# A change to a kernel

A Trainium2 kernel in raw Bass. Each change is traced through the code before it is run; then its result is given, and at the end why.

## The inputs

From the reference program:

~~~python
D_MODEL = 1024
BATCH = 1
SEQ = 512
DEPTH = 1
DEC_BATCH = 8
DEC_SEQ = 8
PAST_LEN = 1024
PAGE_SIZE = 128
C_CONV = 512
CONV_K = 31
N_HEADS = 8
N_KV = 2
HEAD_DIM = 64
HPG = N_HEADS // N_KV
CMP_BLOCK = 32
CMP_STRIDE = 16
CMP_RATIO = CMP_BLOCK // CMP_STRIDE
SEL_BLOCK = 64
N_SEL = 16
WINDOW = 512
Q_BLOCK = 128
ROPE_THETA = 10000.0
FORCE_BONUS = 1000.0
NEG_INF = -1e30
N_GROUPS = 4
EXP_PER_GROUP = 8
N_EXPERTS = N_GROUPS * EXP_PER_GROUP
TOP_K_IN_GROUP = 2
D_EXPERT = 128
EPS = 1e-6
KV_W = N_KV * HEAD_DIM
IN_SPLITS = (2 * C_CONV, N_HEADS * HEAD_DIM, KV_W, KV_W, KV_W, KV_W, KV_W, KV_W, 3 * N_HEADS, 2 * D_MODEL)
IN_COLS = sum(IN_SPLITS)
kernel_name = 'hybrid_conformer_nsa_hmoe_step'
~~~

The reference program's inputs, by name, type and shape:

~~~text
x_prompt: float32 [1, 512, 1024]
x_sample: float32 [8, 8, 1024]
cache_k_cmp: float32 [1, 80, 128, 2, 64]
cache_v_cmp: float32 [1, 80, 128, 2, 64]
cache_k_sel: float32 [1, 80, 128, 2, 64]
cache_v_sel: float32 [1, 80, 128, 2, 64]
state_k_win: float32 [1, 8, 512, 2, 64]
state_v_win: float32 [1, 8, 512, 2, 64]
state_conv: float32 [1, 8, 30, 512]
page_table: int32 [8, 8]
g_mix: float32 [1, 1024]
w_in: float32 [1, 1024, 4376]
w_dw: float32 [1, 31, 512]
b_dw: float32 [1, 512]
conv_norm_g: float32 [1, 512]
conv_norm_b: float32 [1, 512]
w_conv_out: float32 [1, 512, 1024]
w_ck1: float32 [1, 32, 64, 64]
b_ck1: float32 [1, 64]
w_ck2: float32 [1, 64, 64]
w_cv1: float32 [1, 32, 64, 64]
b_cv1: float32 [1, 64]
w_cv2: float32 [1, 64, 64]
w_nsa_out: float32 [1, 512, 1024]
w_o: float32 [1, 1024, 1024]
g_ffn: float32 [1, 1024]
w_rg: float32 [1, 1024, 4]
b_rg: float32 [1, 4]
w_re: float32 [1, 1024, 32]
b_re: float32 [1, 32]
w_gate: float32 [1, 32, 1024, 128]
w_up: float32 [1, 32, 1024, 128]
w_down: float32 [1, 32, 128, 1024]
g_final: float32 [1024]
~~~

## The kernel

This version passes the check below. Parts that the changes do not touch are left out, as marked.

~~~python
from contextlib import ExitStack
import numpy as np
import concourse.bass as bass
from concourse import mybir
F32 = mybir.dt.float32
# ... lines 6 to 11 stand in the diff
P = 128
D = 1024
KD = D // P
SEQ, DB, DS = 512, 8, 8
NS_TOK = DB * DS
T = SEQ + NS_TOK
NT = (T + P - 1) // P
TS = [min(P, T - P * i) for i in range(NT)]
QT = SEQ // P
C = 512
CC = C // P
TAPS = 31
PAD = TAPS - 1
HD = 64
NKV = 2
# ... lines 27 to 33 left out
WB = WIN // P
# ... lines 35 to 39 left out
STR_P = SEQ // 16
STR = STR_S + STR_P
NE = 32
NG = 4
EPG = 8
NR = NG + NE
F = 128
EPS = 1e-6
NEG = -1e30
U0, Q0, KV0, NG0, MG0, NCOL = 0, 1024, 1536, 2304, 2328, 4376
KVN = MG0 - KV0
# ... lines 51 to 68 left out
JOB = {name: n for n, name in enumerate(ORDER)}
# ... lines 70 to 80 left out
J_OUT = len(ORDER)
LATE = [("wo", 0), ("wo", 1), ("n2", 0), ("wo", 2), ("lg", 0), ("n2", 1), ("wo", 3), ("lg", 1), ("n2", 2), ("wo", 4), ("lg", 2), ("n2", 3),
        ("lg", 3), ("n2", 4), ("lg", 4)]
JOB.update({name: J_OUT + 2 * KD + n for n, name in enumerate(LATE)})
J_POS = J_OUT + 2 * KD + len(LATE)
J_INV = J_POS + 1
J_MOE = J_INV + 1
BR = 64
N_OVER = (2 * T - 1) // BR + 1
NBLK = NE + N_OVER
NPAIR = NBLK // 2
NUSUAL = NE // 2 + 3
MAX_OVER = 2 * T // BR
NOWHERE = 65536.0
def build(nc, a):
    o = a["outs"]
    with ExitStack() as ctx:
        def sem(name):
            return ctx.enter_context(nc.semaphore(name))
# ... lines 100 to 102 left out
        def slot(j):
            return ps[:, home_of(j)[0], :]
# ... lines 105 to 121 left out
        def take(eng, *jobs, it=None, per=0):
            highest(eng, filled, [want(j, it, per, 1) for j in jobs])
        def result_of(eng, *jobs, it=None, per=0):
            highest(eng, emptied, [want(j, it, per, 1) for j in jobs])
        def fill(ins, j):
            ins.then_inc(filled[home_of(j)[0]], 1)
        def give(ins, j):
            ins.then_inc(emptied[home_of(j)[0]], 1)
        PAIRS = DB // 2
        class Steps:
            def __init__(self, eng, s):
                self.eng, self.s, self.n, self.base = eng, s, 0, None
            def do(self, ins):
                self.n += 1
                ins.then_inc(self.s, 1)
                self.sync()
            def mark(self, ins):
                self.n += 1
                ins.then_inc(self.s, 1)
            def sync(self):
                v = self.n if self.base is None else self.base + self.n
                self.eng.wait_ge(self.s, v)
# ... lines 144 to 175 left out
        onesC = sb("onesC", [P, P])
# ... lines 177 to 195 left out
        slots_of = sb("slots_of", [P, 2, NPAIR], I32)
# ... lines 197 to 199 left out
        def cut(at, *shape, parts=P, base=None):
            base = arena[:, :] if base is None else base
            n = 1
            for x in shape:
                n *= x
            v = base[0:parts, at:at + n]
            if len(shape) == 2:
                v = v.rearrange("p (a b) -> p a b", b=shape[1])
            if len(shape) == 3:
                v = v.rearrange("p (a b c) -> p a b c", b=shape[1], c=shape[2])
            if len(shape) == 4:
                v = v.rearrange("p (a b c d) -> p a b c d", b=shape[1], c=shape[2], d=shape[3])
            return v
        k1, k2 = keep1[:, :], keep2[:, :]
        mg_flat = mgT[:, :, :].rearrange("p a b -> p (a b)")
# ... lines 215 to 231 left out
        XT = cut(0, NKV, KD, STR, base=mg_flat)
# ... lines 233 to 244 left out
        Pc = [cut(3584 + 256 * s, QT * NKV, STR_P) for s in range(2)]
# ... lines 246 to 268 left out
        sq = cut(0, CC, T, base=h_flat)
        wco = cut(0, CC, D, base=k1)
        wno = [cut(1024 * c, D, base=k2) for c in range(3)] + [cut(12700, D)]
        gfin = cut(3072, D, base=k2)
        mt = cut(11072, 2, T)
# ... lines 274 to 285 stand in the diff
        tri = cut(7910, P, base=mg_flat)
        cv_flat = cv[:, :, :].rearrange("p a b -> p (a b)")
        ye = [cut(1024 * s, D, base=cv_flat) for s in range(2)]
        sil = [cut(2048 + P * s, P, base=cv_flat) for s in range(2)]
        xe = [cut(1024 * s, D, base=k2) for s in range(3)] + [cut(0, D, base=oT_flat)]
# ... lines 291 to 307 stand in the diff
        wgate = [w[:, 0] for w in wgu]
        wup = [w[:, 1] for w in wgu]
        s_first = sem("s_first")
        s_const = sem("s_const")
# ... lines 312 to 379 left out
        s_sub = sem("s_sub")
        s_ex = sem("s_ex")
        s_we = [sem(f"s_we{s}") for s in range(3)]
        s_wd = [sem(f"s_wd{s}") for s in range(3)]
        s_sil = sem("s_sil")
# ... lines 385 to 390 stand in the diff
        s_scat = sem("s_scat")
        s_xe = [sem(f"s_xe{s}") for s in range(4)]
        s_ye = [sem(f"s_ye{s}") for s in range(2)]
        s_got = [sem(f"s_got{i}") for i in range(NT)]
# ... lines 395 to 413 left out
        consts = [
# ... lines 415 to 428 left out
            (onesC[:, :], a["c_ones"]),
# ... lines 430 to 432 left out
        idx_loads = [(pidx[n * 64:(n + 1) * 64, r:r + 1], pt[2 * r + n, :].unsqueeze(1).to_broadcast([NPG, 8]).unsqueeze(2)) for n in range(2) for r in range(DB // 2)]
# ... lines 434 to 469 left out
        def _(sp):
            for i in range(QT):
                sp.dma_start(h[:, i, :], a["x_prompt"][0, i * P:(i + 1) * P, :]).then_inc(s_x, 16)
            sp.dma_start(h[0:NS_TOK, QT, :], a["x_sample"].rearrange("b t d -> (b t) d")).then_inc(s_x, 16)
# ... lines 474 to 545 left out
            sp.dma_start(h[0:NS_TOK, QT, :], a["x_sample"].rearrange("b t d -> (b t) d")).then_inc(s_x, 16)
            take(sp, J_OUT - 1)
            sp.dma_start(wo, a["w_o"][0].rearrange("(k p) n -> p k n", p=P)).then_inc(s_wo, 16)
            sp.dma_start(gfin, a["g_final"].rearrange("(o n) -> o n", o=1).to_broadcast([P, D])).then_inc(s_gfin, 16)
            sp.wait_ge(s_merged, KD)
            with nc.allow_non_contiguous_dma(reason="a few columns"):
                sp.dma_start(wr[:, :, 0:NG], a["w_rg"][0].rearrange("(k p) n -> p k n", p=P)).then_inc(s_wr, 16)
            sp.dma_start(wr[:, :, NG:NR], a["w_re"][0].rearrange("(k p) n -> p k n", p=P)).then_inc(s_wr, 16)
            sp.dma_start(brow[:, 0:NG], a["b_rg"].to_broadcast([P, NG])).then_inc(s_wr, 16)
            sp.dma_start(brow[:, NG:NR], a["b_re"].to_broadcast([P, NE])).then_inc(s_wr, 16)
            sp.dma_start(tri, a["c_tri"]).then_inc(s_wr, 16)
            sp.dma_start(cidx, a["c_idx"].to_broadcast([P, N_CIDX])).then_inc(s_wr, 16)
            def pair_gates_ups(s, experts):
                for w, name in ((wgate, "w_gate"), (wup, "w_up")):
                    for at, e in experts:
                        sp.dma_start(w[s][:, at, :, :].rearrange("p e k f -> p e (k f)"), a[name][0, e].rearrange("e (p k) f -> p e (k f)", p=P)).then_inc(s_we[s], 16)
            def pair_downs(s, experts):
                for at, e in experts:
                    sp.dma_start(wdn[s][:, at, :], a["w_down"][0, e].rearrange("e f n -> f e n")).then_inc(s_wd[s], 16)
# ... lines 565 to 592 left out
            def over(p):
                n = 2 * p - NE
                used = sp.value_load(eid[0:1, n:n + 1], min_val=0, max_val=NE)
                at = [bass.ds(sp.value_load(eid[0:1, N_OVER + n + u:N_OVER + n + u + 1], min_val=0, max_val=NE - 1), 1) for u in range(2)]
# ... lines 597 to 622 left out
            with sp.If(more < NE):
                for s in range(2):
                    sp.wait_ge(s_ye[s], 16 * ((NPAIR + 1 - s) // 2))
# ... lines 626 to 628 left out
            for i in range(NT):
# ... lines 630 to 632 left out
                else:
                    sp.dma_start(o["y_sample"].rearrange("b t d -> (b t) d"), h[0:NS_TOK, i, :]).then_inc(s_out, 16)
# ... lines 635 to 639 left out
        def on(t, i):
            return slice(0, TS[i])
# ... lines 642 to 669 left out
        def _(pool):
# ... lines 671 to 679 left out
            for dst, src in idx_loads:
                with nc.allow_non_contiguous_dma(reason="a few words"):
                    pool.dma_start(dst, src).then_inc(s_idx, 16)
# ... lines 683 to 686 left out
            def rope(i):
# ... lines 688 to 692 left out
                for g in range(NKV):
# ... lines 694 to 701 left out
                    ins = nc.gpsimd.tensor_tensor(y[:, :, g, 1, :], t0, t1, ALU.add)
# ... lines 703 to 723 left out
            pool.dma_start(tok(o["k_sel_p"]), rot[:, 0:QT, 0, :]).then_inc(s_kvout, 16)
            pool.dma_start(tok(o["v_sel_p"]), kv[:, 0:QT, 3 * P:4 * P]).then_inc(s_kvout, 16)
            pool.dma_start(tok(o["k_win_p"]), rot[:, 0:QT, 1, :]).then_inc(s_kvout, 16)
            pool.dma_start(tok(o["v_win_p"]), kv[:, 0:QT, 5 * P:6 * P]).then_inc(s_kvout, 16)
            S64 = slice(0, NS_TOK)
            for name, src in (("k_cmp_s", kv[S64, QT, 0:P]), ("v_cmp_s", kv[S64, QT, P:2 * P]),
                              ("k_sel_s", rot[S64, QT, 0, :]), ("v_sel_s", kv[S64, QT, 3 * P:4 * P])):
                pool.dma_start(rows(o[name]), src).then_inc(s_kvout, 16)
            for b in range(DB):
                rb = slice(b * DS, (b + 1) * DS)
                pool.dma_start(o["k_win_s"][0, b, WIN - DS:WIN].rearrange("t g d -> t (g d)"), rot[rb, QT, 1, :]).then_inc(s_kvout, 16)
                pool.dma_start(o["v_win_s"][0, b, WIN - DS:WIN].rearrange("t g d -> t (g d)"), kv[rb, QT, 5 * P:6 * P]).then_inc(s_kvout, 16)
# ... lines 736 to 742 left out
            pool.dma_start(a["gscratch"], gates[S64, QT, :]).then_inc(s_gsw, 16)
            pool.wait_ge(s_gsw, 16)
            for b in range(DB):
                src = a["gscratch"][b * DS:(b + 1) * DS, :].rearrange("t (h r) -> h t r", r=3)
                pool.dma_start(gS[(b % 2) * 64:(b % 2) * 64 + 64, b // 2, :], src).then_inc(s_gs, 16)
# ... lines 748 to 778 left out
            def queries_of(pair):
                y, z = qbd[pair % 2], kdyn[pair % 2]
                for s in range(2):
                    for g in range(NKV):
                        src = qs[:, s, :, pair * 2 * DS:(pair + 1) * 2 * DS].rearrange("p c (b t) -> p b c t", b=2)
                        dst = y[:, s, :, g * HPG * DS:(g + 1) * HPG * DS].rearrange("p b (c t) -> p b c t", t=DS)
                        nc.gpsimd.tensor_scalar(dst, src, pmod[:, 2 + g:3 + g], None, ALU.mult).then_inc(s_qbd, 1)
# ... lines 786 to 816 left out
            pool.wait_ge(s_slots, 2)
# ... lines 818 to 842 left out
        def _(act):
            for dst, src in firsts:
                with nc.allow_non_contiguous_dma(reason="small vectors, once"):
                    act.dma_start(dst, src).then_inc(s_first, 16)
            act.wait_ge(s_x, 16 * NT)
            act.wait_ge(s_pads, 1)
            for i in range(NT):
                nc.scalar.activation(xs[on(xs, i), i, :], h[on(h, i), i, :], ACT.Square, accum_out=ss[on(ss, i), 0, i:i + 1]).then_inc(s_sq, 1)
# ... lines 851 to 854 left out
            for dst, src in consts:
                with nc.allow_non_contiguous_dma(reason="small vectors, once"):
                    act.dma_start(dst, src).then_inc(s_const, 16)
            for i in range(NT):
# ... lines 859 to 862 left out
                else:
                    half = KVN // 2
                    nc.scalar.activation(kv[0:NS_TOK, i, 0:half], slot(j)[0:NS_TOK, 0:half], ACT.Copy)
                    give(nc.scalar.activation(kv[0:NS_TOK, i, half:], slot(j)[NS_TOK:P, 512:512 + half], ACT.Copy), j)
                if i == QT - 1:
                    result_of(act, j)
                    act.dma_start(tok(o["k_cmp_p"]), kv[:, 0:QT, 0:P]).then_inc(s_kcout, 16)
                    act.dma_start(tok(o["v_cmp_p"]), kv[:, 0:QT, P:2 * P]).then_inc(s_kcout, 16)
            result_of(act, JOB["kv", QT])
            for i in range(NT):
                nc.scalar.activation(gates[on(kv, i), i, :], kv[on(kv, i), i, 6 * P:KVN], ACT.Sigmoid).then_inc(s_gates, 1)
# ... lines 874 to 888 left out
            def upper_halves(n):
                j = JOB["w1", n]
                take(act, j)
                nc.scalar.activation(upper[:, :, 0:STR_S], slot(j)[HD:P, :].rearrange("p (g n) -> p g n", g=NKV), ACT.Copy).then_inc(s_upper, 1)
                j = JOB["w1own", n]
                take(act, j)
                nc.scalar.activation(upper[:, :, STR_S:STR], slot(j)[HD:P, 0:2 * STR_P].rearrange("p (g n) -> p g n", g=NKV), ACT.Copy).then_inc(s_upper, 1)
# ... lines 896 to 930 left out
            def merge_gate(n, src):
                half = T // 2
# ... lines 933 to 952 left out
            def cmp_turned(c):
# ... lines 954 to 956 left out
                nc.scalar.activation(PcT, cbank[0:2 * STR_P, :], ACT.Copy).then_inc(s_cpt, 1)
            def probs_turned(u):
# ... lines 959 to 962 left out
                nc.scalar.activation(x.prob_t[:, 1, 0:x.width], turned[1][:, 0:x.width], ACT.Copy).then_inc(s_pt[1], 1)
            def heads_out(c):
                act.wait_ge(s_pv, (c + 1) * PER_C)
                nc.scalar.activation(oT[:, c, 0:SEQ], obank, ACT.Copy).then_inc(s_oT, 1)
# ... lines 967 to 1013 left out
            give(nc.scalar.activation(halves(rstd), tokens(j), ACT.Copy), j)
# ... lines 1015 to 1018 left out
            for c in range(CC):
                act.wait_ge(s_cn, c + 1)
                nc.scalar.activation(cv[:, c, :], cv[:, c, :], ACT.Silu, scale=cng[:, c:c + 1], bias=cnb[:, c:c + 1]).then_inc(s_silc, 1)
# ... lines 1022 to 1026 left out
            def sample_pair(pair):
# ... lines 1028 to 1042 left out
                nc.scalar.activation(PTs[:, 8:12, :].rearrange("p a b -> p (a b)"), slot(j)[:, 0:512], ACT.Copy)
                nc.scalar.activation(PTn[0:DS, 0:2, :].rearrange("p a b -> p (a b)"), slot(j)[0:DS, 512:768], ACT.Copy)
                give(nc.scalar.activation(PTn[0:NCS, 2, :], slot(j)[0:NCS, 768:896], ACT.Copy), j)
                if more:
                    cmp_turned(pair + 1)
            for pair in range(PAIRS):
                sample_pair(pair)
# ... lines 1050 to 1055 stand in the diff
            nc.scalar.activation(rt[:, 12, 0:NT], rt[:, 12, 0:NT], ACT.Exp).then_inc(s_ex, 1)
            def activate(p):
                j = J_MOE + 4 * p
                take(act, j + 1)
                if p >= 2:
                    result_of(act, j - 7)
                nc.scalar.activation(sil[p % 2], slot(j + 1)[:, 0:F], ACT.Silu).then_inc(s_sil, 1)
            def results(p):
# ... lines 1064 to 1066 left out
                for half in range(2):
                    take(act, j + 2 + half)
                    give(nc.scalar.activation(ye[p % 2][:, half * 512:(half + 1) * 512], slot(j + 2 + half)[:, 0:512], ACT.Copy), j + 2 + half)
# ... lines 1070 to 1078 left out
            with act.If(more < NE):
                experts(NUSUAL, NPAIR)
            for i in range(NT):
                act.wait_ge(s_hy, i + 1)
                nc.scalar.activation(got[0][on(h, i), i, :], h[on(h, i), i, :], ACT.Square, accum_out=ss[on(h, i), 2, i:i + 1]).then_inc(s_sq, 1)
        @block.vector
        def _(dve):
# ... lines 1086 to 1088 left out
            for i in range(NT):
                r = on(h, i)
# ... lines 1091 to 1095 left out
            def gated(c):
# ... lines 1097 to 1099 left out
                half = T // 2
# ... lines 1101 to 1125 left out
            def conv_sample(t0, t1):
# ... lines 1127 to 1129 left out
                weights = wdw[:, :, :].unsqueeze(2).to_broadcast([P, CC, DB, TAPS])
                new = cv[:, :, SEQ:T].rearrange("p c (b t) -> p c b t", t=DS)
                for t in range(t0, t1):
                    if t:
                        dve.wait_ge(s_prod, 2 * t)
                    V.tensor_tensor(cprod, aS[:, :, :, t:t + TAPS], weights, ALU.mult).then_inc(s_prod, 1)
                    dve.wait_ge(s_prod, 2 * t + 1)
                    V.tensor_reduce(new[:, :, :, t], cprod, AX.X, ALU.add).then_inc(s_prod, 1)
# ... lines 1138 to 1141 left out
            def compress_pre(n):
# ... lines 1143 to 1146 left out
                for g in range(NKV):
                    lo = slot(j)[0:HD, g * 512:(g + 1) * 512].rearrange("p (b n) -> p b n", b=DB)
# ... lines 1149 to 1169 left out
            for c in range(CC):
                at = (c // 2) * 512 + (c % 2) * 240
# ... lines 1172 to 1222 left out
            def maxima(u):
                x = unit[u]
                dve.wait_ge(s_score, u + 1)
                V.tensor_reduce(x.stat(0), x.by_branch(x.scores), AX.X, ALU.max, negate=True).then_inc(s_max, 1)
# ... lines 1227 to 1301 left out
            def selected_maxima(pair):
                j, x, v = JOB["sel", pair], imp[pair % 2], sv[pair % 2]
                take(dve, j)
                for hf in range(2):
                    sl = slot(j)[:, hf * 512:(hf + 1) * 512].rearrange("p (r b n) -> p r b n", r=4, n=16)
                    dropped = x[:, 4, hf * 8:(hf + 1) * 8].unsqueeze(1).unsqueeze(3).to_broadcast([P, 4, 8, 16])
                    ins = V.tensor_tensor(sl, sl, dropped, ALU.add)
# ... lines 1309 to 1312 left out
            def scaled(pair):
# ... lines 1314 to 1320 left out
                for lo, hi, c in ((0, PAST, 1), (PAST, PAST + WIN, 2), (CMP0 - 2 * DS, CMP0 - DS, 1), (CMP0 - DS, CMP0, 2), (CMP0, PW, 0)):
                    V.tensor_scalar(x[:, lo:hi], x[:, lo:hi], v[:, 32 + c:33 + c], None, ALU.mult).then_inc(s_scaled, 1)
            def turned_out(pair):
                j = JOB["turn", pair]
                take(dve, j)
                at = SEQ + 2 * pair * DS
                for g in range(NKV):
                    r = slice(g * HD, (g + 1) * HD)
                    src = slot(j)[r, 0:P].rearrange("p (b x) -> p b x", b=2)[:, :, g * 32:(g + 1) * 32].rearrange("p b (c t) -> p b c t", t=DS)
# ... lines 1330 to 1334 left out
            for c in range(CC):
                V.tensor_tensor(cv[:, c, :], cv[:, c, :], rstd, ALU.subtract).then_inc(s_xc, 1)
# ... lines 1337 to 1375 left out
            for m in range(KD):
# ... lines 1377 to 1383 left out
                result_of(dve, j)
                result_of(dve, j + 1)
                V.tensor_tensor(xT[:, m, :], mt[:, 0, :], mt[:, 1, :], ALU.add).then_inc(s_merged, 1)
            def scaled(i):
                dve.wait_ge(s_pow, 1 + i + 1)
                r = on(h, i)
                V.tensor_scalar(xs2[r, i, :], h[r, i, :], rs[r, 1, i:i + 1], None, ALU.mult).then_inc(s_xs, 1)
            dve.wait_ge(s_x, 16 * 2 * NT)
            def merged_out(i):
                j = JOB["wo", i]
                take(dve, j)
                if i < QT:
                    give(V.tensor_tensor(h[:, i, :], h[:, i, :], slot(j), ALU.add), j)
                else:
                    V.tensor_tensor(h[0:NS_TOK, i, 0:512], h[0:NS_TOK, i, 0:512], slot(j)[0:NS_TOK, 0:512], ALU.add)
                    give(V.tensor_tensor(h[0:NS_TOK, i, 512:], h[0:NS_TOK, i, 512:], slot(j)[NS_TOK:P, 512:], ALU.add), j)
            def normed_turned(i):
                j, n = JOB["n2", i], TS[i]
                take(dve, j)
                g = gffn[:, :].unsqueeze(2).to_broadcast([P, KD, n])
                give(V.tensor_tensor(xT[:, :, i * P:i * P + n], slot(j).rearrange("p (k c) -> p k c", c=P)[:, :, 0:n], g, ALU.mult), j)
# ... lines 1405 to 1425 stand in the diff
            for i in (2, 3):
                merged_out(i)
# ... lines 1428 to 1538 stand in the diff
                g = gffn2[:, :].unsqueeze(2).to_broadcast([P, KD, P])
                give(V.tensor_tensor(xeT[p % 2], slot(j).rearrange("p (k c) -> p k c", c=P), g, ALU.mult), j)
            def gate_up(p):
                j, s = J_MOE + 4 * p, p % 2
# ... lines 1543 to 1561 left out
            with dve.If(more < NE):
                experts(NUSUAL, NPAIR)
            dve.wait_ge(s_gfin, 16)
            def final(i):
                dve.wait_ge(s_pow, 1 + NT + i + 1)
                r = on(h, i)
                V.scalar_tensor_tensor(h[r, i, :], h[r, i, :], rs[r, 2, i:i + 1], gfin[r, :], ALU.mult, ALU.mult).then_inc(s_final, 1)
            for i in range(NT):
                r = on(h, i)
                dve.wait_ge(s_got[i], 32)
                st.do(V.scalar_tensor_tensor(h[r, i, :], got[0][r, i, :], rt[r, 15, i:i + 1], h[r, i, :], ALU.mult, ALU.add))
                V.scalar_tensor_tensor(h[r, i, :], got[1][r, i, :], rt[r, 16, i:i + 1], h[r, i, :], ALU.mult, ALU.add).then_inc(s_hy, 1)
# ... lines 1574 to 1577 left out
        def _(pe):
            mm = nc.tensor.matmul
            tr = nc.tensor.transpose
            def norm_transposes(j0, src):
# ... lines 1582 to 1599 left out
            for i in range(NT):
# ... lines 1601 to 1606 left out
                else:
                    half = KVN // 2
# ... lines 1609 to 1616 left out
            for c in range(CC):
                for half in range(2):
                    at = (c // 2) * 512 + (c % 2) * 240 + half * 120
# ... lines 1620 to 1647 left out
            def own_turned(n):
                j = JOB["own", n]
                src = (raw[0], raw_own)[n]
# ... lines 1651 to 1745 left out
            def merge_gate(n, out, k0=0, k1=KD):
                half = T // 2
# ... lines 1748 to 1792 left out
            def cmp_scores(c):
                if c:
                    pe.wait_ge(s_cpt, c)
                for qt in range(QT):
                    at = cbank[:, qt * NKV * STR_P:(qt + 1) * NKV * STR_P]
# ... lines 1798 to 1806 left out
            def cmp_values(c):
# ... lines 1808 to 1810 left out
                mm(obank, vcB[:, :], PcT, start=True, stop=False, skip_group_check=True).then_inc(s_heads, 1)
# ... lines 1812 to 1831 left out
            def keys(pair, *ns):
                for n in ns:
# ... lines 1834 to 1836 left out
                    for p in range(NPG):
                        src = kraw[n][:, p, :] if n < 2 else kwraw[:, p // WB, p % WB, :]
# ... lines 1839 to 1961 left out
            for m in range(KD):
                mc = slice(m * P, (m + 1) * P)
# ... lines 1964 to 1967 left out
            def merged_out(i):
                j = JOB["wo", i]
                claim(pe, j)
                if i < QT:
                    for lo in (0, 512):
                        for k in range(KD):
                            last = mm(slot(j)[:, lo:lo + 512], xT[:, k, i * P:(i + 1) * P], wo[:, k, lo:lo + 512], start=k == 0, stop=k == KD - 1)
                else:
                    for k in range(KD):
                        for b in range(2):
                            last = mm(slot(j)[b * NS_TOK:(b + 1) * NS_TOK, b * 512:(b + 1) * 512], xT[:, k, SEQ:T], wo[:, k, b * 512:(b + 1) * 512],
                                      start=k == 0, stop=k == KD - 1)
                fill(last, j)
            def normed_turned(i):
# ... lines 1982 to 1986 left out
                fill(last, j)
            def logits(i):
                j, n = JOB["lg", i], TS[i]
                result_of(pe, JOB["n2", i])
                pe.wait_ge(s_wr, 16 * 6)
                claim(pe, j)
                for k in range(KD):
                    last = mm(slot(j)[0:n, 0:NR], xT[:, k, i * P:i * P + n], wr[:, k, :], start=k == 0, stop=k == KD - 1)
                fill(last, j)
# ... lines 1996 to 1998 left out
            for i in range(2, NT):
                merged_out(i)
                logits(i - 2)
                normed_turned(i - 1)
# ... lines 2003 to 2022 stand in the diff
                pe.wait_ge(s_xe[p % 4], 16 * (p // 4 + 1))
                claim(pe, j)
                for k in range(KD):
                    last = tr(slot(j)[:, k * P:(k + 1) * P], xe[p % 4].rearrange("c (p k) -> c p k", k=KD)[:, :, k], ident[:, :])
                fill(last, j)
            def gates_ups(p):
# ... lines 2029 to 2031 left out
                for k in range(KD):
                    for u in range(2):
                        last = mm(slot(j + 1)[u * BR:(u + 1) * BR, 0:2 * F], xeT[p % 2][:, k, u * BR:(u + 1) * BR], wgu[p % N_WBUF][:, :, u, k, :],
                                  start=k == 0, stop=k == KD - 1)
                fill(last, j + 1)
# ... lines 2037 to 2039 left out
            def downs(p):
                j = J_MOE + 4 * p
                for half in range(2):
                    claim(pe, j + 2 + half, after=(j + 1,) if half == 0 else ())
                    if half == 0:
                        pe.wait_ge(s_wd[p % N_WBUF], loaded(p, 1))
                    for u in range(2):
                        last = mm(slot(j + 2 + half)[u * BR:(u + 1) * BR, 0:512], hidT[p % 2][:, u * BR:(u + 1) * BR],
                                  wdn[p % N_WBUF][:, u, half * 512:(half + 1) * 512], start=True, stop=True)
                    fill(last, j + 2 + half)
# ... lines 2050 to 2117 left out
def kernel(**inputs):
# ... lines 2119 to 2127 left out
    args["gscratch"] = nc.dram_tensor("gscratch", (NS_TOK, 3 * NH), F32).ap()
# ... lines 2129 to 2132 left out
~~~

## The check

Each version is built for the chip and then run in the instruction-level simulator with its race detector on. The run must end, and the outputs must be finite and agree with the reference within bounds. A version can fail by a data race, a semaphore race, a deadlock, NaN or inf, wrong values, a read of memory that it has not written, or a refusal by the build. The simulator fills memory that was never written with NaN and refuses most reads of bytes that still belong to an earlier tile. The race detector takes semaphore waits and drains, with what follows from them, as order. Queue order serves between TensorE's matmuls and transposes, except in the row-tile case below; on another engine it does not order a compute instruction's write after an earlier compute instruction's read, whatever the distance. It also counts as data races, when nothing orders them, two engines on one PSUM bank and 32-partition quadrant, reads included; two matmuls from different row tiles of one tiling mode into one bank and quadrant; and two Pool instructions in which different Q7 cores both read or both write the same 16 partitions, the cores being counted from each operand's start partition. A wait on an engine's compute instruction covers its earlier compute instructions. Most reads of SBUF or PSUM bytes last written under another tensor's name are refused, padding included.

## Change 1, to the kernel above

~~~diff
--- before.py
+++ after.py
@@ -6,6 +6,7 @@
 BF16 = mybir.dt.bfloat16
 I32 = mybir.dt.int32
 U16 = mybir.dt.uint16
+U32 = mybir.dt.uint32
 ALU = mybir.AluOpType
 ACT = mybir.ActivationFunctionType
 AX = mybir.AxisListType
@@ -274,12 +275,11 @@
         wo = cut(0, KD, D)
         xs2 = cut(0, NT, D, base=k1)
         wr = cut(0, KD, NR, base=mg_flat)
-        lg = cut(288, NT, NR, base=mg_flat)
+        lg = cut(8050, NT, 8 + NE, base=mg_flat)
         brow = cut(632, NR, base=mg_flat)
         N_CIDX = NG + EPG + NE + N_OVER + MAX_OVER
         cidx = cut(670, N_CIDX, base=mg_flat)
         rt = cut(780, 26, NT * NE, base=mg_flat)
-        place = cut(8050, 2 * NT * NE, base=mg_flat)
         grid = cut(5140, NE * max(N_OVER, MAX_OVER), base=mg_flat)
         run = [cut(5760 + 48 * s, 16 + NE, base=mg_flat) for s in range(2)]
         xeT = [cut(5860 + 1024 * s, KD, P, base=mg_flat) for s in range(2)]
@@ -291,17 +291,26 @@
         hid = [cut(1024 + P * s, P, base=oT_flat) for s in range(2)]
         hidT = [cut(1280 + P * s, P, base=oT_flat) for s in range(2)]
         got = [cut(0, NT, D, base=k1), cut(0, NT, D)]
-        edges = cut(8400, NBLK, base=mg_flat)
+        best_g, best = cut(8250, NT, 8, base=mg_flat), cut(8290, NT, 8, base=mg_flat)
+        which_g, which = cut(8330, NT, 8, base=mg_flat).bitcast(U32), cut(8370, NT, 8, base=mg_flat).bitcast(U32)
+        block_id = cut(288, NBLK, base=mg_flat)
         rows64 = cut(8450, BR, base=mg_flat)
-        tok1 = cut(8514, 2 * NT, base=mg_flat)
+        token_hi = cut(8514, 2 * NT, base=mg_flat)
         q_id = cut(8524, 1, base=mg_flat)
-        slot_at = cut(8526, 2 * NT, base=mg_flat)
-        block_no = cut(8536, 2 * NT, base=mg_flat)
-        found = cut(8546, 6, NPAIR, base=mg_flat)
+        slot_at, block_no, row_no = (cut(8526 + 10 * n, 2 * NT, base=mg_flat) for n in range(3))
+        slot_i, block_i = slot_at.bitcast(I32), block_no.bitcast(I32)
+        found = cut(8556, 5, NPAIR, base=mg_flat)
         xT_flat = xT[:, :, :].rearrange("p a b -> p (a b)")
-        passed = cut(0, 2 * NT, NBLK + 1, base=xT_flat)
-        in_block = cut(520, 2 * NT, NBLK, base=xT_flat)
-        in_row = cut(1040, 2 * NT, BR, base=xT_flat)
+        in_row = cut(0, NT * BR, base=cv_flat).bitcast(BF16).rearrange("p (x r) -> p x r", r=BR)
+        in_block = cut(NT * BR, NT * NBLK, base=cv_flat).bitcast(BF16).rearrange("p (x b) -> p x b", b=NBLK)
+        codes = cut(NT * (BR + NBLK), 2 * NT * NBLK, base=cv_flat).bitcast(BF16).rearrange("p (x c b) -> p x c b", c=2, b=NBLK)
+        tri_b, ones_b = (cut(4940 + 64 * n, P // 2, base=mg_flat).bitcast(BF16) for n in range(2))
+        chosen = rt[:, 9, 0:NT * NE // 2].bitcast(BF16)
+        so_far = rt[:, 10, 0:(NT + 1) * NE // 2].bitcast(BF16)
+        e_no, g_no, one_e, over_at = (rt[:, 17, NE * n:NE * (n + 1)] for n in range(4))
+        n_over = rt[:, 18, 0:NE].bitcast(I32)
+        row_at = rt[:, 18, NE:NE + 2 * NT]
+        shift = rt[:, 18, 2 * NE:3 * NE]
         N_WBUF = 3
         wgu = [cut(6144 * s, 2, 2, KD, P) for s in range(2)] + [cut(0, 2, 2, KD, P, base=k1)]
         wdn = [cut(6144 * s + 4096, 2, D) for s in range(2)] + [cut(2304, 2, D, base=xT_flat)]
@@ -385,6 +394,8 @@
         s_hid = sem("s_hid")
         s_hidT = sem("s_hidT")
         s_onehot = sem("s_onehot")
+        s_chosen = sem("s_chosen")
+        s_lo = sem("s_lo")
         s_slots = sem("s_slots")
         s_xpad = sem("s_xpad")
         s_eid = sem("s_eid")
@@ -1050,6 +1061,8 @@
             for i in range(NT):
                 result_of(act, JOB["wo", i])
                 nc.scalar.activation(xs2[on(h, i), i, :], h[on(h, i), i, :], ACT.Square, accum_out=ss[on(h, i), 1, i:i + 1]).then_inc(s_sq, 1)
+            act.wait_ge(s_onehot, 1)
+            nc.scalar.activation(codes[:, :, 1, :], in_block, ACT.Copy, scale=q_id).then_inc(s_lo, 1)
             act.wait_ge(s_sub, 1)
             nc.scalar.activation(rt[:, 5, 0:NT * NG], rt[:, 5, 0:NT * NG], ACT.Exp).then_inc(s_ex, 1)
             act.wait_ge(s_sub, 2)
@@ -1405,21 +1418,48 @@
             def logits(i):
                 j, r = JOB["lg", i], on(h, i)
                 take(dve, j)
-                give(V.tensor_tensor(lg[r, i, :], slot(j)[r, 0:NR], brow[r, :], ALU.add), j)
+                V.tensor_tensor(lg[r, i, 0:NG], slot(j)[r, 0:NG], brow[r, 0:NG], ALU.add)
+                give(V.tensor_tensor(lg[r, i, 8:], slot(j)[r, NG:NR], brow[r, NG:NR], ALU.add), j)
+                result_of(dve, j)
+            def choose(i):
+                r, t = on(h, i), slice(i * NE, (i + 1) * NE)
+                st.do(V.max(best_g[r, i, :], lg[r, i, 0:8]))
+                st.do(V.max_index(which_g[r, i, :], best_g[r, i, :], lg[r, i, 0:8]))
+                st.do(V.tensor_scalar(rt[r, 0, 0:NE], g_no[r, :], which_g[r, i, 0:1], NEG, ALU.not_equal, ALU.mult))
+                st.do(V.tensor_tensor(rt[r, 1, 0:NE], lg[r, i, 8:], rt[r, 0, 0:NE], ALU.add))
+                st.do(V.max(best[r, i, :], rt[r, 1, 0:NE]))
+                st.do(V.max_index(which[r, i, :], best[r, i, :], rt[r, 1, 0:NE]))
+                st.do(V.tensor_scalar(first[r, t], e_no[r, :], which[r, i, 0:1], None, ALU.is_equal))
+                st.do(V.scalar_tensor_tensor(chosen[r, t], e_no[r, :], which[r, i, 1:2], first[r, t], ALU.is_equal, ALU.add))
+                if i:
+                    V.tensor_tensor(so_far[r, (i + 1) * NE:(i + 2) * NE], so_far[r, t], chosen[r, t], ALU.add).then_inc(s_chosen, 1)
+                else:
+                    V.tensor_copy(so_far[:, NE:2 * NE], chosen[:, 0:NE]).then_inc(s_chosen, 1)
+                V.tensor_scalar(second[r, t], e_no[r, :], which[r, i, 1:2], None, ALU.is_equal)
+                st.do(V.tensor_scalar(row_at.rearrange("p (n t) -> p n t", n=2)[r, :, i], which[r, i, 0:2], float(BR), None, ALU.mult))
+                if i == QT - 1:
+                    st.do(V.tensor_copy(so_far[NS_TOK:, NT * NE:], so_far[NS_TOK:, QT * NE:NT * NE]))
             merged_out(0)
             scaled(0)
-            st.do(V.memset(lg, 0.0))
+            first, second = rt[:, 20, 0:NT * NE], rt[:, 21, 0:NT * NE]
+            for t, x in ((lg[:, :, 0:NG], 0.0), (lg[:, :, NG:8], NEG), (best, 0.0), (best_g, 0.0), (rt[:, 20:22, :], 0.0), (row_at, 0.0), (one_e, 1.0), (ones_b, 1.0)):
+                V.memset(t, x)
+            st.do(V.memset(rt[:, 23, 0:NE + 1], 0.0))
             dve.wait_ge(s_wr, 16 * 6)
             c0 = NG + EPG
             e_row, blocks, limits = cidx[:, c0:c0 + NE], cidx[:, c0 + NE:c0 + NE + N_OVER], cidx[:, c0 + NE + N_OVER:N_CIDX]
-            V.tensor_copy(edges[:, 0:NE], e_row)
-            V.tensor_scalar(edges[:, NE:NBLK], blocks, float(BR), float(BR * NE), ALU.mult, ALU.add)
+            st.do(V.tensor_scalar(e_no, e_row, 1.0 / BR, None, ALU.mult))
+            for g in range(NG):
+                V.memset(g_no[:, g * EPG:(g + 1) * EPG], float(g))
+            V.tensor_scalar(over_at, e_row, -1.0, float(BR * (NE - 1)), ALU.mult, ALU.add)
+            V.tensor_copy(block_id[:, 0:NE], e_no)
+            V.tensor_scalar(block_id[:, NE:NBLK], blocks, float(NE), None, ALU.add)
             for n in range(2):
-                V.tensor_scalar(rows64[:, n * 32:(n + 1) * 32], e_row, 1.0 / BR, float(32 * n - BR), ALU.mult, ALU.add)
-                st.do(V.tensor_scalar(tok1[:, n * NT:(n + 1) * NT], blocks[:, 0:NT], float(P), float(P), ALU.mult, ALU.add))
+                V.tensor_scalar(rows64[:, n * NE:(n + 1) * NE], e_no, float(n * NE), None, ALU.add)
+                V.tensor_scalar(token_hi[:, n * NT:(n + 1) * NT], blocks[:, 0:NT], float(P // 64), float(T // 64 * n), ALU.mult, ALU.add)
+            V.tensor_scalar(tri_b, tri, float(C), None, ALU.mult)
             st.do(V.tensor_reduce(q_id, tri, AX.X, ALU.add))
-            st.do(V.tensor_scalar(q_id, q_id, -float(C), None, ALU.mult))
-            st.do(V.tensor_scalar(tok1, tok1, q_id, None, ALU.add))
+            st.do(V.tensor_scalar(q_id, q_id, -float(C), float(P), ALU.mult, ALU.add))
             merged_out(1)
             scaled(1)
             normed_turned(0)
@@ -1428,111 +1468,69 @@
                 scaled(i)
                 logits(i - 2)
                 normed_turned(i - 1)
+                choose(i - 2)
             merged_out(4)
             logits(2)
             normed_turned(3)
             scaled(4)
+            choose(2)
             logits(3)
             normed_turned(4)
+            choose(3)
             logits(4)
-            result_of(dve, JOB["lg", NT - 1])
-            lgG, lgE = lg[:, :, 0:NG], lg[:, :, NG:NR].rearrange("p t (g e) -> p t g e", g=NG)
+            choose(4)
+            def wide_at(x, w):
+                return x.unsqueeze(2).to_broadcast([P, 2 * NT, w])
+            by_tile = lambda x: x.rearrange("p (t e) -> p t e", e=NE)
+            run = rt[:, 23, 0:NE + 1]
+            jump, at_place = rt[:, 2, 0:NT * NE], rt[:, 3, 0:NT * NE]
+            prod = rt[:, 6:8, 0:NT * NE]
+            take(dve, J_POS)
+            at, total = slot(J_POS)[:, 0:NT * NE], slot(J_POS)[:, NT * NE:(NT + 1) * NE]
+            st.do(V.tensor_scalar(n_over, total, -1.0, 0.0, ALU.add, ALU.max))
+            st.do(V.tensor_scalar(n_over, n_over, 6, None, ALU.arith_shift_right))
+            st.do(V.tensor_tensor_scan(run[:, 1:], one_e, n_over, 0.0, ALU.mult, ALU.add))
+            st.do(V.scalar_tensor_tensor(shift, run[:, 0:NE], float(BR), over_at, ALU.mult, ALU.add))
+            st.do(V.scalar_tensor_tensor(by_tile(jump), by_tile(at), float(BR), shift.unsqueeze(1).to_broadcast([P, NT, NE]), ALU.is_ge, ALU.mult))
+            give(V.tensor_tensor(at_place, jump, at, ALU.add), J_POS)
+            result_of(dve, J_POS)
+            st.do(V.tensor_tensor(prod, rt[:, 20:22, 0:NT * NE], at_place.unsqueeze(1).to_broadcast([P, 2, NT * NE]), ALU.mult))
+            st.do(V.tensor_reduce(row_no, prod.rearrange("p c (t e) -> p (c t) e", e=NE), AX.X, ALU.add))
+            st.do(V.tensor_tensor(slot_i, row_no, row_at, ALU.add))
+            st.do(V.tensor_scalar(block_i, slot_i, 6, None, ALU.arith_shift_right))
+            st.mark(V.scalar_tensor_tensor(row_no, block_i, -float(BR), slot_i, ALU.mult, ALU.add))
+            V.tensor_tensor(in_block, block_id.unsqueeze(1).to_broadcast([P, 2 * NT, NBLK]), wide_at(block_i, NBLK), ALU.is_equal).then_inc(s_onehot, 1)
+            st.sync()
+            V.tensor_tensor(in_row, rows64.unsqueeze(1).to_broadcast([P, 2 * NT, BR]), wide_at(row_no, BR), ALU.is_equal)
+            dve.wait_ge(s_onehot, 1)
+            V.tensor_tensor(codes[:, :, 0, :], in_block, wide_at(token_hi, NBLK), ALU.mult).then_inc(s_onehot, 1)
+            take(dve, J_INV)
+            st.do(V.tensor_scalar(found[:, 0, :], slot(J_INV)[:, 0:NPAIR], 64.0, None, ALU.mult))
+            give(V.tensor_tensor(found[:, 1, :], found[:, 0, :], slot(J_INV)[:, NPAIR:2 * NPAIR], ALU.add), J_INV)
+            result_of(dve, J_INV)
+            st.do(V.tensor_scalar(found[:, 2, :], found[:, 1, :], 0.0, NOWHERE, ALU.is_equal, ALU.mult))
+            st.do(V.scalar_tensor_tensor(found[:, 3, :], found[:, 1, :], -1.0, found[:, 2, :], ALU.add, ALU.add))
+            st.do(V.tensor_scalar(found[:, 4, :], found[:, 3, :], float(T), -float(T), ALU.is_ge, ALU.mult))
+            V.tensor_tensor(slots_of[:, 0, :], found[:, 3, :], found[:, 4, :], ALU.add).then_inc(s_slots, 1)
+            V.tensor_copy(slots_of[:, 1, :], found[:, 3, :]).then_inc(s_slots, 1)
             v3 = lambda n, w: rt[:, n, 0:NT * w].rearrange("p (t w) -> p t w", w=w)
-            wide = lambda x, w: x.to_broadcast([P, NT, w])
-            def first_best(best, eq, x, w, idx, out):
-                st.do(V.tensor_reduce(best[:, :, 0], x, AX.X, ALU.max))
-                st.do(V.tensor_tensor(eq, x, wide(best, w), ALU.is_equal))
-                ib = idx.unsqueeze(1).to_broadcast([P, NT, w])
-                st.do(V.tensor_tensor(eq, eq, ib, ALU.mult))
-                st.do(V.tensor_reduce(v3(19, 1)[:, :, 0], eq, AX.X, ALU.max))
-                st.do(V.tensor_tensor(out, ib, wide(v3(19, 1), w), ALU.is_equal))
-            gm, gsel, leg, oh1, oh2 = v3(0, 1), v3(2, NG), v3(7, EPG), v3(9, EPG), v3(11, EPG)
-            first_best(gm, v3(1, NG), lgG, NG, cidx[:, 0:NG], gsel)
-            V.tensor_tensor(v3(5, NG), lgG, wide(gm, NG), ALU.subtract).then_inc(s_sub, 1)
-            pick = rt[:, 6, 0:NT * NE].rearrange("p (t g e) -> p t g e", g=NG, e=EPG)
-            st.do(V.tensor_tensor(pick, lgE, gsel.unsqueeze(3).to_broadcast([P, NT, NG, EPG]), ALU.mult))
-            st.do(V.tensor_reduce(leg, pick.rearrange("p t g e -> p t e g"), AX.X, ALU.add))
-            first_best(v3(3, 1), v3(8, EPG), leg, EPG, cidx[:, NG:NG + EPG], oh1)
-            st.do(V.scalar_tensor_tensor(v3(10, EPG), oh1, NEG, leg, ALU.mult, ALU.add))
-            first_best(v3(4, 1), v3(8, EPG), v3(10, EPG), EPG, cidx[:, NG:NG + EPG], oh2)
-            V.tensor_tensor(rt[:, 12, 0:NT], rt[:, 4, 0:NT], rt[:, 3, 0:NT], ALU.subtract).then_inc(s_sub, 1)
-            dve.wait_ge(s_ex, 2)
-            st.do(V.tensor_reduce(rt[:, 13, 0:NT], v3(5, NG), AX.X, ALU.add))
-            V.tensor_scalar(rt[:, 14, 0:NT], rt[:, 12, 0:NT], 1.0, None, ALU.add)
-            st.do(V.reciprocal(rt[:, 13, 0:NT], rt[:, 13, 0:NT]))
-            st.do(V.reciprocal(rt[:, 14, 0:NT], rt[:, 14, 0:NT]))
-            st.do(V.tensor_tensor(rt[:, 15, 0:NT], rt[:, 13, 0:NT], rt[:, 14, 0:NT], ALU.mult))
-            st.do(V.tensor_tensor(rt[:, 16, 0:NT], rt[:, 15, 0:NT], rt[:, 12, 0:NT], ALU.mult))
-            by_e = lambda x: x.rearrange("p t (g e) -> p t g e", g=NG)
-            first, second, either = v3(20, NE), v3(21, NE), v3(22, NE)
-            for oh, out in ((oh1, first), (oh2, second)):
-                st.do(V.tensor_tensor(by_e(out), gsel.unsqueeze(3).to_broadcast([P, NT, NG, EPG]),
-                                      oh.unsqueeze(2).to_broadcast([P, NT, NG, EPG]), ALU.mult))
-            V.tensor_tensor(either, first, second, ALU.add).then_inc(s_sub, 1)
-            st.do(V.memset(run[0], 0.0))
-            st.do(V.memset(run[1], 0.0))
-            take(dve, J_POS)
-            give(V.tensor_scalar(place, slot(J_POS)[:, 0:2 * NT * NE], float(C), None, ALU.mult), J_POS)
-            result_of(dve, J_POS)
-            before = place[:, 0:NT * NE]
-            tile_ends = place[:, NT * NE:2 * NT * NE]
-            for i in range(1, NT):
-                n = slice(i * NE, (i + 1) * NE)
-                st.do(V.tensor_tensor(tile_ends[:, n], tile_ends[:, n], tile_ends[:, (i - 1) * NE:i * NE], ALU.add))
-            total = tile_ends[:, (NT - 1) * NE:]
-            st.do(V.tensor_tensor(before[:, NE:], before[:, NE:], tile_ends[:, 0:(NT - 1) * NE], ALU.add))
-            cells = lambda n, w: grid[:, 0:n * w].rearrange("p (n w) -> p n w", w=w)
-            over = cells(NE, MAX_OVER)
-            st.do(V.tensor_tensor(over, total.unsqueeze(2).to_broadcast([P, NE, MAX_OVER]), limits.unsqueeze(1).to_broadcast([P, NE, MAX_OVER]), ALU.is_gt))
-            n_over = rt[:, 23, 0:NE]
-            st.do(V.tensor_reduce(n_over, over, AX.X, ALU.add))
-            st.do(V.tensor_copy(run[0][:, 16:16 + NE], n_over))
-            src = 0
-            for step in (1, 2, 4, 8, 16):
-                st.do(V.tensor_tensor(run[1 - src][:, 16:16 + NE], run[src][:, 16:16 + NE], run[src][:, 16 - step:16 - step + NE], ALU.add))
-                src = 1 - src
-            ends = run[src][:, 16:16 + NE]
-            shift = rt[:, 25, 0:NE]
-            st.do(V.tensor_tensor(shift, ends, n_over, ALU.subtract))
-            st.do(V.tensor_scalar(shift, shift, float(BR), float(BR * (NE - 1)), ALU.mult, ALU.add))
-            st.do(V.tensor_tensor(shift, shift, e_row, ALU.subtract))
-            both = rt[:, 20:22, 0:NT * NE].rearrange("p c x -> p (c x)")
-            prod = rt[:, 0:2, 0:NT * NE].rearrange("p c x -> p (c x)")
-            prod_t = prod.rearrange("p (t e) -> p t e", e=NE)
-            at, row, jump = rt[:, 6, 0:2 * NT], rt[:, 7, 0:2 * NT], rt[:, 8, 0:2 * NT]
-            st.do(V.tensor_tensor(prod.rearrange("p (c x) -> p c x", c=2), both.rearrange("p (c x) -> p c x", c=2),
-                                  before.unsqueeze(1).to_broadcast([P, 2, NT * NE]), ALU.mult))
-            st.do(V.tensor_reduce(at, prod_t, AX.X, ALU.add))
-            for out, by_expert in ((row, e_row), (jump, shift)):
-                st.do(V.tensor_tensor(prod_t, both.rearrange("p (t e) -> p t e", e=NE), by_expert.unsqueeze(1).to_broadcast([P, 2 * NT, NE]), ALU.mult))
-                st.do(V.tensor_reduce(out, prod_t, AX.X, ALU.add))
-            st.do(V.tensor_tensor(row, row, at, ALU.add))
-            st.do(V.scalar_tensor_tensor(jump, at, float(BR), jump, ALU.is_ge, ALU.mult))
-            st.do(V.tensor_tensor(slot_at, row, jump, ALU.add))
-            take(dve, JOB["lg", NT - 1])
-            wide_at = lambda x, w: x.unsqueeze(2).to_broadcast([P, 2 * NT, w])
-            st.do(V.memset(passed[:, :, NBLK:], 0.0))
-            st.do(V.tensor_tensor(passed[:, :, 0:NBLK], wide_at(slot_at, NBLK), edges.unsqueeze(1).to_broadcast([P, 2 * NT, NBLK]), ALU.is_ge))
-            st.do(V.tensor_reduce(block_no, passed[:, :, 0:NBLK], AX.X, ALU.add))
-            st.do(V.scalar_tensor_tensor(block_no, block_no, -float(BR), slot_at, ALU.mult, ALU.add))
-            V.tensor_tensor(in_row, rows64.unsqueeze(1).to_broadcast([P, 2 * NT, BR]), wide_at(block_no, BR), ALU.is_equal).then_inc(s_onehot, 1)
-            st.do(V.tensor_tensor(in_block, passed[:, :, 0:NBLK], passed[:, :, 1:], ALU.subtract))
-            V.tensor_tensor(in_block, in_block, wide_at(tok1, NBLK), ALU.mult).then_inc(s_onehot, 1)
-            owner = cells(N_OVER, NE)
-            st.do(V.tensor_tensor(owner, ends.unsqueeze(1).to_broadcast([P, N_OVER, NE]), blocks.unsqueeze(2).to_broadcast([P, N_OVER, NE]), ALU.is_le))
+            V.tensor_tensor(v3(5, NG), lg[:, :, 0:NG], best_g[:, :, 0:1].to_broadcast([P, NT, NG]), ALU.subtract).then_inc(s_sub, 1)
+            V.tensor_tensor(rt[:, 12, 0:NT], best[:, :, 1], best[:, :, 0], ALU.subtract).then_inc(s_sub, 1)
+            owner = grid[:, 0:N_OVER * NE].rearrange("p (n w) -> p n w", w=NE)
+            st.do(V.tensor_tensor(owner, run[:, 1:].unsqueeze(1).to_broadcast([P, N_OVER, NE]), blocks.unsqueeze(2).to_broadcast([P, N_OVER, NE]), ALU.is_le))
             owners = rt[:, 24, 0:N_OVER]
             st.do(V.tensor_reduce(owners, owner, AX.X, ALU.add))
             V.tensor_copy(eid[:, 0:N_OVER], owners).then_inc(s_eid, 1)
             V.tensor_scalar(eid[:, N_OVER:], owners, float(NE - 1), None, ALU.min).then_inc(s_eid, 1)
-            take(dve, J_INV)
-            give(V.tensor_copy(found[:, 0:2, :].rearrange("p a b -> p (a b)"), slot(J_INV)[:, 0:2 * NPAIR]), J_INV)
-            result_of(dve, J_INV)
-            st.do(V.tensor_tensor(found[:, 2, :], found[:, 0, :], found[:, 1, :], ALU.add))
-            V.tensor_scalar(found[:, 4, :], found[:, 1, :], 0.0, float(T), ALU.is_gt, ALU.mult)
-            st.do(V.tensor_scalar(found[:, 3, :], found[:, 2, :], 0.0, NOWHERE, ALU.is_equal, ALU.mult))
-            st.do(V.scalar_tensor_tensor(found[:, 5, :], found[:, 2, :], -1.0, found[:, 3, :], ALU.add, ALU.add))
-            V.tensor_copy(slots_of[:, 0, :], found[:, 5, :]).then_inc(s_slots, 1)
-            V.tensor_tensor(slots_of[:, 1, :], found[:, 5, :], found[:, 4, :], ALU.add).then_inc(s_slots, 1)
+            def weights():
+                dve.wait_ge(s_ex, 2)
+                st.do(V.tensor_reduce(rt[:, 13, 0:NT], v3(5, NG), AX.X, ALU.add))
+                V.tensor_scalar(rt[:, 14, 0:NT], rt[:, 12, 0:NT], 1.0, None, ALU.add)
+                st.do(V.reciprocal(rt[:, 13, 0:NT], rt[:, 13, 0:NT]))
+                st.do(V.reciprocal(rt[:, 14, 0:NT], rt[:, 14, 0:NT]))
+                st.do(V.tensor_tensor(rt[:, 15, 0:NT], rt[:, 13, 0:NT], rt[:, 14, 0:NT], ALU.mult))
+                st.do(V.tensor_tensor(rt[:, 16, 0:NT], rt[:, 15, 0:NT], rt[:, 12, 0:NT], ALU.mult))
+            weights()
             def put_rows(p):
                 j = J_MOE + 4 * p
                 take(dve, *([j, j - 7] if p >= 2 else [j]))
@@ -2003,20 +2001,23 @@
             logits(3)
             normed_turned(4)
             logits(4)
-            pe.wait_ge(s_sub, 3)
+            pe.wait_ge(s_chosen, QT)
             claim(pe, J_POS)
-            for weights, at in ((tri, 0), (onesC[:, :], NT * NE)):
-                for r, lo, hi in ((slice(0, P), 0, QT * NE), (on(h, QT), QT * NE, NT * NE)):
-                    last = mm(slot(J_POS)[:, at + lo:at + hi], weights[r, :], rt[r, 22, lo:hi], start=True, stop=True)
-            fill(last, J_POS)
+            at = slot(J_POS)
+            mm(at[:, NE:NT * NE], ones_b, so_far[:, NE:NT * NE], start=True, stop=False, skip_group_check=True)
+            mm(at[:, 0:NE], tri_b, chosen[:, 0:NE], start=True, stop=True, skip_group_check=True)
+            mm(at[:, NE:QT * NE], tri_b, chosen[:, NE:QT * NE], start=False, stop=True, skip_group_check=True)
+            pe.wait_ge(s_chosen, NT)
+            mm(at[:, QT * NE:NT * NE], tri_b[0:NS_TOK, :], chosen[0:NS_TOK, QT * NE:], start=False, stop=True, skip_group_check=True)
+            fill(mm(at[:, NT * NE:(NT + 1) * NE], ones_b, so_far[:, NT * NE:], start=True, stop=True, skip_group_check=True), J_POS)
             pe.wait_ge(s_onehot, 2)
+            pe.wait_ge(s_lo, 1)
             claim(pe, J_INV)
-            for half in range(2):
-                for n in range(2):
-                    for i in range(NT):
-                        r, x = on(h, i), n * NT + i
-                        last = mm(slot(J_INV)[half * BR:(half + 1) * BR, n * NPAIR:(n + 1) * NPAIR], in_row[r, x, :],
-                                  in_block[r, x, :].rearrange("p (a b) -> p a b", b=2)[:, :, half], start=i == 0, stop=i == NT - 1)
+            for x in range(2 * NT):
+                r = on(h, x % NT)
+                for half in range(2):
+                    last = mm(slot(J_INV)[half * BR:(half + 1) * BR, 0:2 * NPAIR].rearrange("p (c a) -> p c a", c=2), in_row[r, x, :],
+                              codes[r, x, :, :].rearrange("p c (a b) -> p c a b", b=2)[:, :, :, half], start=x == 0, stop=x == 2 * NT - 1)
             fill(last, J_INV)
             def turn(p):
                 j = J_MOE + 4 * p
~~~

### Trace

1. Hunks in order.
 - Names: U32 is added. `lg` moves to 8050 with 40 columns per tile, and `place` goes.
 - Views in mg_flat: `best_g`, `best`, `which_g`, `which`, `block_id`, `token_hi`, `row_no` and a smaller `found`. Views in cv_flat: `in_row`, `in_block`, `codes` as BF16. Views in `rt` rows 9, 10, 17, 18.
 - Semaphores s_chosen and s_lo.
 - ScalarE: one Copy into `codes[:, :, 1, :]`.
 - VectorE: logits split in two, a per-tile `choose`, new constants, a rewritten slot computation, and weights placed last.
 - TensorE: J_POS becomes five matmuls in one bank, and J_INV twenty with BF16 operands.

2. Do the new views overlap? N_OVER = 1151//64+1 = 18, NBLK = 50, NPAIR = 25.
 - `lg` 8050..8250, `best_g` ..8290, `best` ..8330, `which_g` ..8370, `which` ..8410, `rows64` 8450..8514, `token_hi` ..8524, `q_id` 8524, three tens from 8526 to 8556, `found` ..8681.
 - `tri` is 7910..8038, `block_id` 288..338 after `wr` (0..288), `rt` 780..4940, `tri_b` and `ones_b` 4940..5068, grid from 5140. All are disjoint.
 - In cv_flat, `in_row` has 320 words (640 BF16 = 10×64), `in_block` 250 words (10×50), `codes` 500 words (10×2×50), ending at 1070. `ye` takes these bytes later, after `take(act, j + 2 + half)`, which follows J_INV on TensorE.

3. May VectorE overwrite mg_flat at 8050 so early? The memsets follow `merged_out(0)`, whose `take` waits on matmuls that read the merged xT. The merged adds wait `result_of(dve, j)` on their inputs, so earlier reads of mgT by those multiplies are behind a wait.

4. `choose(0)`: logits end with `result_of(dve, j)`, so `lg[r,0,:]` has landed. Columns 4..7 hold NEG from the memset, so `V.max` over 8 sees four real groups. `g_no not_equal which_g` times NEG masks 24 experts. `chosen` and `first` are written by `st.do`. `so_far[:, 32:64]` copies `chosen[:, 0:32]`, s_chosen = 1.
 Trip i = 2: slot 3 = slot 2 + chosen 2. Slot 2 was covered by the later `st.do` of `row_at`.
 Trip i = 3: slot 4 is written, then `so_far[64:, 160:192]` is copied from columns 128..160, after the `st.do` wait.
 Trip i = 4: rows 0..63 of slot 5 are written, s_chosen = 5. Every row of slot 5 is therefore written before TensorE reads it. Slot 0 is never read.

5. J_POS on TensorE. `at[:, 0:192]` is 768 bytes of float32, all within the first 2 KiB bank of the slot.
 - First: `mm(at[:, NE:NT * NE], ones_b, so_far[...], start=True, stop=False, ...)` clears the bank's bits, writes the earlier-tile counts into columns 32..159 and sets their bits.
 - Second: `mm(at[:, 0:NE], tri_b, chosen[:, 0:NE], start=True, stop=True, ...)`. Does this touch only columns 0..31? In data, yes; in bits, no. The Trainium skill's PSUM page says a start matmul clears the written bits over the whole 2 KiB bank in each quadrant it writes, whichever bytes it writes. All four quadrants are written, so the bits of columns 32..159 become clear, data kept.
 - Third: `mm(at[:, NE:QT * NE], tri_b, ..., start=False)`. The bits of 32..127 are clear, so it overwrites rather than adds. The earlier-tile counts are lost for tiles 1..3.
 - Fourth: columns 128..159 with `start=False` overwrite likewise.
 - Fifth: columns 160..191 with start=True, correct by itself, with nothing accumulated afterwards.
 `skip_group_check=True` on each call indicates that the group check does not stop this. It is the page's case of two groups in one bank both using the start flag: no error, lost partial sums.

6. What follows? `at` holds only the rank within a tile, while `total` is right. An expert e with tokens in tiles 0 and 1 gives both first tokens `at` = 0. With `row_at` = 64e, both get slot 64e. In J_INV both contribute to block e, row 0, and the matmul adds their codes: with tokens 3 and 130, 64·hi+lo = 4 + 131 = 135, so `found[:, 3, :]` = 134, a token that is neither.
 With 1152 assignments over five tiles and 32 experts, an average expert has about 36 rows, of which only the largest tile's count of slots stays distinct. Most assignments therefore have no block row with their own index.

7. Where does that show? `slots_of[:, 1, :]` steers the rows written to the place that `got` later reads, waiting `s_got[i]` ≥ 32. The scatter and gather lines, and the allocation of that scratch, are left out. Far fewer than 1152 distinct rows are now written. If the rest are unwritten scratch, they carry the simulator's NaN, and `V.scalar_tensor_tensor(h..., got[0]..., ALU.mult, ALU.add)` passes it to the outputs. If that scratch held finite data, the result would be finite and wrong.

8. Remaining places.
 - Slot arithmetic on right inputs: total 65 gives n_over = 64>>6 = 1; at = 64 gives 64e + 64 + 64·run + 64·31 − 64e, block 32 + run, row 0. Correct.
 - Codes: q_id = 128 − (127−p) = p+1 and token_hi = 2t + 9n, so 64·hi + lo − 1 = 128t + p + 576n. Values up to 128 are exact in BF16.
 - ScalarE waits `s_onehot` 1, VectorE brings it to 2, TensorE waits 2 and s_lo 1. s_sub is raised only after J_INV, while ScalarE's Copy precedes its s_sub wait, so no cycle.
 - J_INV: the halves write partitions 0..63 and 64..127, different quadrants, each with start at x = 0 only; both bit sets stay independent.
 - New operands: VectorE reads one PSUM tensor per instruction at `by_tile(at)` and at `jump, at`. That is legal.

9. Weighing: the certain fault is the second start matmul in J_POS, which erases the carry between tiles on every schedule. No race, deadlock or refusal precedes it on the printed lines. Most result rows then go unwritten, so the forecast is NaN from the row scratch reaching the outputs, with plain wrong values as the alternative should those rows be finite.

Verdict before the run: it produces NaN or inf (chance of passing: 12 in 100).

### Result

The version produced NaN or inf.

~~~text
NonfiniteError: yscratch has 121856 nan elements, 92.96875%
~~~

## Trying a fix

Step 5 found it: the `start=True` on `at[:, 0:NE]`. Of the 131072 elements implied, 121856 are 119 of 128 rows of 1024, the unwritten `yscratch` rows of steps 6 and 7. A repair must let only the `ones_b` matmul open the bank.

~~~diff
--- before.py
+++ after.py
@@ -2006,5 +2006,5 @@
             at = slot(J_POS)
             mm(at[:, NE:NT * NE], ones_b, so_far[:, NE:NT * NE], start=True, stop=False, skip_group_check=True)
-            mm(at[:, 0:NE], tri_b, chosen[:, 0:NE], start=True, stop=True, skip_group_check=True)
+            mm(at[:, 0:NE], tri_b, chosen[:, 0:NE], start=False, stop=True, skip_group_check=True)
             mm(at[:, NE:QT * NE], tri_b, chosen[:, NE:QT * NE], start=False, stop=True, skip_group_check=True)
             pe.wait_ge(s_chosen, NT)
~~~

The first matmul clears the bank's bits in all four quadrants and sets only those of columns 32 to 159. Columns 0 to 31 are therefore overwritten, while the later `tri_b` products add to the carry. The last start matmul writes `total` and nothing accumulates after it. Slots become distinct. The remaining risk is a race or a wrong value in the rewritten routing that the NaN hid; the printed waits and arithmetic make that the smaller chance. Chance of passing: 85 in 100.

The patched version passed the check.

The pass confirms that `start=False` on `at[:, 0:NE]` cures the fault; the patched version was not run on a chip. It gives up nothing and adds no wait. "A repair must let only the `ones_b` matmul open the bank" is too strong: the final matmul into `at[:, NT * NE:(NT + 1) * NE]` also starts that bank, harmlessly, since nothing accumulates after it, and a start on `at[:, 0:NE]` issued before the first `ones_b` matmul would be harmless too. Tying the rows to `yscratch` rests on left-out scatter and gather lines.

## Why change 1 failed

The deciding rule is on the Trainium skill's PSUM page: a start matmul clears the written bits of the whole 2 KiB bank in each quadrant it writes, and a later matmul without the flag overwrites where the bit is clear.

Before the change nothing accumulated in J_POS: each matmul had start and stop, and VectorE added the carry in `tile_ends`.

A chip would be harmed: the clearing is measured on trn2, without an error raised (this kernel not run).

The trace in hindsight. The forecast was right, and steps 5 and 6 decided it; both hold. Step 3 leaned on partly left-out lines of the merge loop. Step 7 guessed the unwritten scratch, since scatter and gather are not printed; the result settles that doubt. Steps 7 and 9 had the NaN reach the outputs, while the message names only `yscratch`. The patched version passed with the slot arithmetic, codes and J_INV of step 8 untouched.

To carry over. When matmul groups in one PSUM bank and quadrant are merged or reordered, list the start flags in issue order: any start between a group's first matmul and its later adds drops that group's partial sum, even on disjoint columns.
